# A change to a kernel

A Trainium2 kernel in Tile. Each change is traced through the code before it is run; then its result is given, and at the end why.

## The inputs

From the reference program:

~~~python
D_MODEL = 1024
BATCH = 1
SEQ = 256
DEPTH = 1
HEAD_DIM = 64
N_GROUPS = 4
GROUP_WIDTH = D_MODEL // N_GROUPS
H_FOX = GROUP_WIDTH // HEAD_DIM
H_DIFF = GROUP_WIDTH // HEAD_DIM
DIFF_QK_DIM = HEAD_DIM // 2
H_DSA = GROUP_WIDTH // HEAD_DIM
H_IDX = 4
D_IDX = 64
K_SEL_MAX = 256
CONV_CH = GROUP_WIDTH
CONV_WIDTH = 31
Q_BLOCK = 128
NUM_BUCKETS = 32
MAX_DISTANCE = 128
N_BIAS_HEADS = H_DIFF + H_DSA
N_EXPERTS = 32
TOP_K = 4
D_FF = D_MODEL
SWIGLU_LIMIT = 7.0
SWIGLU_ALPHA = 1.702
FORGET_BIAS_INIT = 4.0
DEEPNORM_ALPHA = (2 * DEPTH) ** 0.25
DEEPNORM_BETA = (8 * DEPTH) ** -0.25
LN_EPS = 1e-5
IN_WIDTHS = (GROUP_WIDTH, GROUP_WIDTH, GROUP_WIDTH, H_FOX,
             GROUP_WIDTH, GROUP_WIDTH, GROUP_WIDTH,
             GROUP_WIDTH, GROUP_WIDTH, GROUP_WIDTH, H_IDX * D_IDX, D_IDX, H_IDX,
             2 * CONV_CH)
N_IN = sum(IN_WIDTHS)
SPLIT_POINTS = tuple(sum(IN_WIDTHS[:i + 1]) for i in range(len(IN_WIDTHS) - 1))
V_SLOTS = (2, 6, 9)
F_SLOT = 3
~~~

The reference program's inputs, by name, type and shape:

~~~text
x: float32 [1, 256, 1024]
rel_bias: float32 [32, 8]
w_in: float32 [1, 1024, 3144]
forget_b: float32 [1, 4]
diff_lambda: float32 [1, 4, 32]
diff_norm_g: float32 [1, 64]
conv_w: float32 [1, 31, 256]
conv_b: float32 [1, 256]
conv_ln_g: float32 [1, 256]
conv_ln_b: float32 [1, 256]
w_out: float32 [1, 1024, 1024]
ln1_g: float32 [1, 1024]
ln1_b: float32 [1, 1024]
router_w: float32 [1, 1024, 32]
router_b: float32 [1, 32]
w_gu: float32 [1, 32, 1024, 2048]
b_gu: float32 [1, 32, 2048]
w_down: float32 [1, 32, 1024, 1024]
b_down: float32 [1, 32, 1024]
ln2_g: float32 [1, 1024]
ln2_b: float32 [1, 1024]
~~~

## The kernel

This version passes the check below.

~~~python
import math
from contextlib import ExitStack
import numpy as np
import concourse.bass as bass
import concourse.tile as tile
from concourse import mybir
from concourse.bass import ds
import concourse._compat as _compat
def _warn_once_fixed(msg, *args, **kwargs):
    pass
_compat.warn_once_per_call_stack = _warn_once_fixed
_compat.log.warn_once_per_call_stack = _warn_once_fixed
try:
    bass.log.warn_once_per_call_stack = _warn_once_fixed
except Exception:
    pass
F32 = mybir.dt.float32
I32 = mybir.dt.int32
AF = mybir.ActivationFunctionType
OP = mybir.AluOpType
AX = mybir.AxisListType
PSUM = bass.MemoryType.PSUM
L, D, E, CAP, SLOTS = 256, 1024, 32, 64, 64
ALPHA = 2 ** 0.25
EPS = 1e-5
LAMBDA_INIT = 0.8 - 0.6 * math.exp(0.0)
NEG = -1e30
BIG = 3e38
RING = 6
SLOT = 4096
_W = (256, 256, 256, 4, 256, 256, 256, 256, 256, 256, 256, 64, 4, 512)
_N = ("fq", "fk", "fv", "ff", "dq", "dk", "dv", "sq", "sk", "sv", "iq", "ik", "iw", "cu")
_OFF = {n: (sum(_W[:i]), w) for i, (n, w) in enumerate(zip(_N, _W))}
CHUNKS = (("iq", "ik", "ik", "iw", "ff"), ("cu",), ("sq", "sk"), ("sv", "fv"), ("fq", "fk"), ("dq", "dk"), ("dv",))
CW = [sum(_OFF[n][1] for n in c) for c in CHUNKS]
_CONST = [("ident", 128), ("tri", 128), ("strict", 128), ("iota", 64), ("causal", 256), ("ones", 128)]
_PAR = [("fb", 4), ("rb", 32), ("lam", 128), ("dng", 64), ("cw", 62), ("cb", 2), ("clg", 2), ("clb", 2),
        ("g1", 8), ("b1", 8), ("rw", 256)]
PK = {}
_o = 0
for _n, _w in _CONST + _PAR:
    PK[_n] = (_o, _w)
    _o += _w
PKW = _o
def _buckets():
    n = np.arange(L)
    nf = np.maximum(n, 1).astype(np.float32)
    large = 16 + (np.log(nf / np.float32(16)) / np.float32(math.log(128 / 16)) * np.float32(16)).astype(np.int32)
    return np.where(n < 16, n, np.minimum(large, 31))
def layout(x, rel_bias, w_in, forget_b, diff_lambda, diff_norm_g, conv_w, conv_b, conv_ln_g, conv_ln_b,
           w_out, ln1_g, ln1_b, router_w, router_b, w_gu, b_gu, w_down, b_down, ln2_g, ln2_b):
    f = np.float32
    A = {}
    A["xt"] = np.ascontiguousarray(x[0].T.reshape(8, 128, L).transpose(1, 0, 2))
    A["xs"] = np.ascontiguousarray(x[0].reshape(2, 128, D).transpose(1, 0, 2))
    for i, c in enumerate(CHUNKS):
        w = np.concatenate([w_in[0][:, _OFF[n][0]:_OFF[n][0] + _OFF[n][1]] for n in c], axis=1)
        A[f"wi{i}"] = np.ascontiguousarray(w.reshape(8, 128, CW[i]).transpose(1, 0, 2)).reshape(128, 8 * CW[i])
    wo = w_out[0].reshape(8, 128, D).transpose(1, 0, 2)
    A["wo0"] = np.ascontiguousarray(wo[:, 4:8]).reshape(128, SLOT)
    A["wo1"] = np.ascontiguousarray(wo[:, 0:4]).reshape(128, SLOT)
    we = np.empty((E, 6, 128, SLOT), f)
    we[:, 0:4].reshape(E, 4, 128, 2, 2, D)[...] = (
        w_gu[0].reshape(E, 4, 2, 128, D, 2).transpose(0, 1, 3, 2, 5, 4))
    we[:, 4:6].reshape(E, 2, 128, 4, D)[...] = w_down[0].reshape(E, 2, 4, 128, D).transpose(0, 1, 3, 2, 4)
    A["we"] = we
    A["bg"] = np.ascontiguousarray(
        b_gu[0].reshape(E, 2, 512, 2).transpose(3, 1, 0, 2).reshape(128, 512))
    A["bd"] = np.concatenate([b_down[0], ln1_g, ln1_b, ln2_g, ln2_b], axis=0)
    i = np.arange(128)
    P = {}
    P["ident"] = (i[:, None] == i[None]).astype(f)
    P["tri"] = (i[:, None] <= i[None]).astype(f)
    P["strict"] = (i[:, None] < i[None]).astype(f)
    P["iota"] = np.broadcast_to(np.arange(1, 65, dtype=f), (128, 64))
    k = np.arange(L)
    P["causal"] = np.where(k[None] <= i[:, None] + 128, 0.0, NEG).astype(f)
    P["ones"] = np.ones((128, 128), f)
    P["fb"] = np.broadcast_to(forget_b, (128, 4))
    P["rb"] = np.broadcast_to(router_b, (128, 32))
    P["lam"] = np.broadcast_to(diff_lambda.reshape(1, 128), (128, 128))
    P["dng"] = np.broadcast_to(diff_norm_g, (128, 64))
    P["cw"] = conv_w[0].T.reshape(2, 128, 31).transpose(1, 0, 2).reshape(128, 62)
    for n, a in (("cb", conv_b), ("clg", conv_ln_g), ("clb", conv_ln_b)):
        P[n] = a[0].reshape(2, 128).T
    P["g1"] = ln1_g[0].reshape(8, 128).T
    P["b1"] = ln1_b[0].reshape(8, 128).T
    P["rw"] = router_w[0].reshape(8, 128, 32).transpose(1, 0, 2).reshape(128, 256)
    A["pk"] = np.ascontiguousarray(np.concatenate([np.asarray(P[n], f) for n, _ in _CONST + _PAR], axis=1))
    dist = i[:, None] + 128 - k[None]
    t5 = rel_bias[_buckets()[np.maximum(dist, 0)]]
    t5 = np.where((dist >= 0)[..., None], t5, f(NEG)).astype(f)
    A["t5"] = np.ascontiguousarray(t5.transpose(0, 2, 1))
    return A
def body(ctx, tc, nc, A, out, dbg=None, cap=CAP):
    pk_p = ctx.enter_context(tc.tile_pool(name="pk", bufs=1))
    ring = ctx.enter_context(tc.tile_pool(name="ring", bufs=RING))
    ps = ctx.enter_context(tc.tile_pool(name="ps", bufs=1, space=PSUM))
    ctx.enter_context(tc.manual_schedule())
    V, S, T, G = nc.vector, nc.scalar, nc.tensor, nc.gpsimd
    def dump(name, t):
        if dbg and name in dbg:
            nc.sync.dma_start(dbg[name], t)
    def bank(tag, shape, name=None):
        return ps.tile(shape, F32, name=name or tag, tag=tag)
    srcs = [(A[f"wi{i}"], 8 * CW[i]) for i in range(len(CHUNKS))] + [(A["wo0"], SLOT), (A["wo1"], SLOT)]
    srcs += [(A["we"][e, c], SLOT) for e in range(E) for c in range(6)]
    tiles = []
    def prefetch():
        n = len(tiles)
        if n < len(srcs):
            src, w = srcs[n]
            t = ring.tile([128, SLOT], F32, name="w", tag="w")
            nc.sync.dma_start(t[:, :w], src)
            tiles.append(t)
    pk = pk_p.tile([128, PKW], F32, name="pkt")
    def par(n, a=None):
        o, w = PK[n]
        return pk[:, o:o + w]
    ident = par("ident")
    z = pk_p.tile([128, 2, D], F32, name="z")
    bg = pk_p.tile([128, 512], F32, name="bg")
    bd = pk_p.tile([36, D], F32, name="bd")
    rwg = pk_p.tile([128, 8, 32], F32, name="rwg")
    R1 = pk_p.tile([128, 2, 32], F32, name="R1")
    gates = pk_p.tile([128, 2, 32], F32, name="gates")
    flag = pk_p.tile([1, 1], I32, name="flag")
    fe = ExitStack()
    fp = fe.enter_context(tc.tile_pool(name="fe", bufs=1))
    fw = fe.enter_context(tc.tile_pool(name="few", bufs=2))
    xt = fp.tile([128, 8, L], F32, name="xt", tag="xt")
    nc.scalar.dma_start(xt, A["xt"])
    prefetch()
    nc.scalar.dma_start(pk, A["pk"])
    for _ in range(RING - 1):
        prefetch()
    t5 = fp.tile([128, 8, L], F32, name="t5", tag="t5")
    nc.gpsimd.dma_start(t5, A["t5"])
    nc.gpsimd.dma_start(bg, A["bg"])
    nc.gpsimd.dma_start(bd, A["bd"])
    half = pk_p.tile([128, 4], F32, name="half")
    V.memset(half, -0.5)
    def rsqrt(t):
        G.tensor_tensor(t, t, half[:, :t.shape[1]], op=OP.pow)
    def wi(i):
        return tiles[i][:, :8 * CW[i]].rearrange("p (k n) -> p k n", k=8)
    nbank = [0]
    def mbank(shape, name):
        t = bank(f"m{nbank[0] % 4}", shape, name)
        nbank[0] += 1
        return t
    def projT(i, c0, nb, dst, scale=1.0, width=128):
        w = wi(i)
        p = mbank([128, nb, L], "pj")
        for b in range(nb):
            for k in range(8):
                T.matmul(p[:, b], w[:, k, c0 + b * 128:c0 + (b + 1) * 128], xt[:, k], start=k == 0, stop=k == 7)
        if dst is not None:
            S.activation(dst, p, AF.Copy, scale=scale)
        return p
    def projR(i, c0, n, dst):
        w = wi(i)
        for tb in range(2):
            p = mbank([128, n], "pr")
            for k in range(8):
                T.matmul(p, xt[:, k, tb * 128:(tb + 1) * 128], w[:, k, c0:c0 + n], start=k == 0, stop=k == 7)
            S.activation(dst[:, tb], p, AF.Copy)
    iq = fp.tile([128, 2, L], F32, name="iq", tag="iq")
    ik = fp.tile([128, 1, L], F32, name="ik")
    iwf = fp.tile([128, 2, 8], F32, name="iwf")
    projT(0, 0, 2, iq)
    projT(0, 256, 1, ik)
    projR(0, 384, 8, iwf)
    prefetch()
    selm = [None, fp.tile([128, L], F32, name="selm1")]
    selm[0] = fp.tile([128, 128], F32, name="selm0")
    iw16 = fp.tile([128, 2, 4], F32, name="iw16")
    V.tensor_scalar(iw16, iwf[:, :, 0:4], 1.0 / 16, None, op0=OP.mult)
    isc = {}
    for qb in (1, 0):
        kl = 128 * (qb + 1)
        R = fw.tile([128, 2, 2, L], F32, name="R", tag="s4")
        pp = [bank(f"r{2 * (1 - qb) + par_}", [128, 2, L], "is") for par_ in range(2)]
        for h in range(4):
            r = slice(64 * (h % 2), 64 * (h % 2) + 64)
            T.matmul(pp[h % 2][:, h // 2, :kl], iq[r, h // 2, qb * 128:qb * 128 + 128], ik[r, 0, :kl],
                     start=True, stop=True)
        for par_ in range(2):
            S.activation(R[:, par_, :, :kl], pp[par_][:, :, :kl], AF.Relu)
        sc = fp.tile([128, L], F32, name=f"isc{qb}")[:, :kl]
        mask = par("causal")[:, L - kl:]
        for h in range(4):
            V.scalar_tensor_tensor(sc, R[:, h % 2, h // 2, :kl], iw16[:, qb, h:h + 1], mask if h == 0 else sc,
                                   op0=OP.mult, op1=OP.add)
        isc[qb] = sc
    def topk(qb):
        sc = isc[qb]
        for r in range(8):
            m8 = fw.tile([128, 8], F32, name="m8", tag="m8")
            V.max(m8, sc)
            V.match_replace(sc, m8, sc, -BIG)
        V.tensor_scalar(selm[qb], sc, -2e38, NEG, op0=OP.is_gt, op1=OP.mult)
    topk(1)
    topk(0)
    dbias = [fp.tile([128, 4, 128], F32, name="dbias0"), fp.tile([128, 4, L], F32, name="dbias1")]
    for qb in (0, 1):
        kl = 128 * (qb + 1)
        for h in range(4):
            G.tensor_tensor(dbias[qb][:, h], t5[:, 4 + h, L - kl:], selm[qb], op=OP.add)
    cga = fp.tile([128, 2, 30 + L], F32, name="cga")
    V.memset(cga[:, :, :30], 0.0)
    pa = projT(1, 0, 2, None)
    pg = projT(1, 256, 2, None)
    sg = fw.tile([128, 2, L], F32, name="sg", tag="s2")
    S.activation(sg, pg, AF.Sigmoid)
    V.tensor_tensor(cga[:, :, 30:], pa, sg, op=OP.mult)
    prefetch()
    cv = fp.tile([128, 2, L], F32, name="cv")
    cw = par("cw").rearrange("p (b j) -> p b j", b=2)
    for b in range(2):
        V.tensor_scalar(cv[:, b], cga[:, b, 0:L], cw[:, b, 0:1], par("cb")[:, b:b + 1], op0=OP.mult, op1=OP.add)
        for j in range(1, 31):
            V.scalar_tensor_tensor(cv[:, b], cga[:, b, j:j + L], cw[:, b, j:j + 1], cv[:, b],
                                   op0=OP.mult, op1=OP.add)
    sq = fp.tile([128, 2, L], F32, name="sq", tag="sq")
    sk = fp.tile([128, 2, L], F32, name="sk", tag="sk")
    projT(2, 0, 2, sq, 0.125)
    projT(2, 256, 2, sk)
    prefetch()
    sfv = fp.tile([128, 2, 512], F32, name="sfv")
    projR(3, 0, 512, sfv)
    prefetch()
    yT = fp.tile([128, 8, L], F32, name="yT")
    mx = fp.tile([128, 4, 2, 4], F32, name="mx")
    sm = fp.tile([128, 4, 2, 4], F32, name="sm")
    def scores64(q, k, qb, extra=None):
        kl = 128 * (qb + 1)
        pp = [bank(f"r{a}", [128, 2, L], "sc") for a in range(2)]
        for h in range(4):
            r = slice(64 * (h % 2), 64 * (h % 2) + 64)
            T.matmul(pp[h % 2][:, h // 2, :kl], q[r, h // 2, qb * 128:qb * 128 + 128], k[r, h // 2, :kl],
                     start=True, stop=extra is None)
            if extra is not None:
                extra(pp[h % 2][:, h // 2, :kl], h, qb)
        return pp
    def softmax(gi, qb, srcs_, biases, nm):
        kl = 128 * (qb + 1)
        Pt = fw.tile([128, nm, L], F32, name="Pt", tag="Pt")
        m = mx[:, gi, qb]
        s = sm[:, gi, qb]
        for i in range(nm):
            V.tensor_tensor_reduce(Pt[:, i, :kl], srcs_[i], biases[i], 1.0, -BIG, OP.add, OP.max, m[:, i:i + 1])
        V.tensor_scalar(m, m, -1.0, None, op0=OP.mult)
        for i in range(nm):
            S.activation(Pt[:, i, :kl], Pt[:, i, :kl], AF.Exp, bias=m[:, i:i + 1], accum_out=s[:, i:i + 1])
        V.reciprocal(s, s)
        return Pt, s
    def transp(Pt, qb, PT):
        if qb == 0:
            p = bank("r2", [128, 4, 128], "tp")
            for h in range(4):
                T.transpose(p[:, h], Pt[:, h, :128], ident)
            S.activation(PT[:, :, 0], p, AF.Copy)
        else:
            for hp in range(2):
                p = bank(f"r{3 - hp}", [128, 2, 2, 128], "tp")
                for a in range(2):
                    for kb in range(2):
                        T.transpose(p[:, a, kb], Pt[:, 2 * hp + a, kb * 128:kb * 128 + 128], ident)
                S.activation(PT[:, 2 * hp:2 * hp + 2, 1:3], p, AF.Copy)
    def attn64(gi, q, k, v, v0, biasf, y0, extra=None):
        PT = fp.tile([128, 4, 3, 128], F32, name="PT", tag="PT")
        for qb in (1, 0):
            kl = 128 * (qb + 1)
            pp = scores64(q, k, qb, extra)
            Pt, s = softmax(gi, qb, [pp[h % 2][:, h // 2, :kl] for h in range(4)],
                            [biasf(h, qb) for h in range(4)], 4)
            for h in range(4):
                V.tensor_scalar(Pt[:, h, :kl], Pt[:, h, :kl], s[:, h:h + 1], None, op0=OP.mult)
            transp(Pt, qb, PT)
        py = bank("r2", [128, 2, L], "py")
        for h in range(4):
            r = slice(64 * (h % 2), 64 * (h % 2) + 64)
            c = v0 + 64 * h
            T.matmul(py[r, h // 2], v[:, 0, c:c + 64], PT[:, h, 0:2], start=True, stop=False)
            T.matmul(py[r, h // 2, 128:], v[:, 1, c:c + 64], PT[:, h, 2], start=False, stop=True)
        S.activation(yT[:, y0:y0 + 2], py, AF.Copy)
    attn64(2, sq, sk, sfv, 0, lambda h, qb: dbias[qb][:, h], 4)
    fq = fp.tile([128, 2, L], F32, name="fq", tag="iq")
    fk = fp.tile([128, 2, L], F32, name="fk")
    projT(4, 0, 2, fq, 0.125)
    projT(4, 256, 2, fk)
    prefetch()
    lf = fp.tile([128, 2, 4], F32, name="lf")
    nlf = fp.tile([128, 2, 4], F32, name="nlf")
    fb = par("fb")[:, None, :].to_broadcast([128, 2, 4])
    V.tensor_tensor(lf, iwf[:, :, 4:8], fb, op=OP.add)
    V.tensor_scalar(nlf, lf, -1.0, None, op0=OP.mult)
    V.tensor_tensor(lf, lf, nlf, op=OP.min)
    S.activation(lf, lf, AF.Exp)
    S.activation(lf, lf, AF.Ln, bias=1.0)
    V.scalar_tensor_tensor(nlf, nlf, 0.0, lf, op0=OP.max, op1=OP.add)
    tri = par("tri")
    triw = fp.tile([128, L], F32, name="triw")
    V.tensor_copy(triw[:, :128], tri)
    V.memset(triw[:, 128:], 1.0)
    def decay(o, h, qb):
        kl = 128 * (qb + 1)
        T.matmul(o, nlf[:, 0, h:h + 1].to_broadcast([128, 128]), triw[:, :kl], start=False, stop=qb == 0)
        if qb:
            T.matmul(o[:, 128:], nlf[:, 1, h:h + 1].to_broadcast([128, 128]), tri, start=False, stop=True)
    attn64(0, fq, fk, sfv, 256, lambda h, qb: par("causal")[:, L - 128 * (qb + 1):], 0, decay)
    dq = fp.tile([128, 2, L], F32, name="dq", tag="sq")
    dk = fp.tile([128, 2, L], F32, name="dk", tag="sk")
    dv = fp.tile([128, 2, 256], F32, name="dv")
    projT(5, 0, 2, dq, 32 ** -0.5)
    projT(5, 256, 2, dk)
    prefetch()
    projR(6, 0, 256, dv)
    prefetch()
    lt = fp.tile([128, 2, 32], F32, name="lt")
    lam4 = par("lam").rearrange("p (a b c) -> p a b c", a=2, b=2)
    V.tensor_tensor(lt, lam4[:, :, 0], lam4[:, :, 1], op=OP.mult)
    ls = fp.tile([128, 2], F32, name="ls")
    V.tensor_reduce(ls, lt, AX.X, OP.add)
    S.activation(ls, ls, AF.Exp)
    nlam = fp.tile([128, 1], F32, name="nlam")
    V.tensor_tensor(nlam, ls[:, 1:2], ls[:, 0:1], op=OP.subtract)
    V.tensor_scalar(nlam, nlam, -LAMBDA_INIT, None, op0=OP.add)
    dng = fp.tile([128, 64], F32, name="dng")
    V.tensor_scalar(dng, par("dng"), 1.0 - LAMBDA_INIT, None, op0=OP.mult)
    PT = fp.tile([128, 4, 3, 128], F32, name="PTd", tag="PT")
    for qb in (1, 0):
        kl = 128 * (qb + 1)
        pp = [bank(f"r{a}", [128, 2, L], "ds") for a in range(4)]
        for hp in range(2):
            for a in range(4):
                r = slice(32 * a, 32 * a + 32)
                T.matmul(pp[a][:, hp, :kl], dq[r, hp, qb * 128:qb * 128 + 128], dk[r, hp, :kl], start=True, stop=True)
        Pd = fw.tile([128, 4, L], F32, name="Pd", tag="s4")
        for hp in range(2):
            Pt, s = softmax(1 + 2 * hp, qb, [pp[a][:, hp, :kl] for a in range(4)],
                            [t5[:, 2 * hp + a // 2, L - kl:] for a in range(4)], 4)
            s2 = s.rearrange("p (h m) -> p h m", m=2)[:, :, 1]
            V.tensor_scalar(s2, s2, nlam, None, op0=OP.mult)
            for j in range(2):
                d = Pd[:, 2 * hp + j, :kl]
                V.tensor_scalar(d, Pt[:, 2 * j, :kl], s[:, 2 * j:2 * j + 1], None, op0=OP.mult)
                V.scalar_tensor_tensor(d, Pt[:, 2 * j + 1, :kl], s[:, 2 * j + 1:2 * j + 2], d, op0=OP.mult, op1=OP.add)
        transp(Pd, qb, PT)
        py = bank("r1", [128, 4, 64], "pyd")
        for h in range(4):
            for kb in range(qb + 1):
                T.matmul(py[:, h], PT[:, h, qb + kb], dv[:, kb, 64 * h:64 * h + 64], start=kb == 0, stop=kb == qb)
        yd = fw.tile([128, 4, 64], F32, name="yd", tag="s2")
        y2 = fw.tile([128, 4, 64], F32, name="y2", tag="s2")
        rs = fw.tile([128, 4], F32, name="rs", tag="rs")
        S.activation(yd, py, AF.Copy)
        V.tensor_tensor(y2, yd, yd, op=OP.mult)
        V.tensor_reduce(rs, y2, AX.X, OP.add)
        V.tensor_scalar(rs, rs, 1.0 / 64, EPS, op0=OP.mult, op1=OP.add)
        rsqrt(rs)
        V.tensor_tensor(yd, yd, rs[:, :, None].to_broadcast([128, 4, 64]), op=OP.mult)
        V.tensor_tensor(yd, yd, dng[:, None, :].to_broadcast([128, 4, 64]), op=OP.mult)
        p = bank("r0", [128, 2, 128], "tyd")
        for a in range(2):
            T.transpose(p[:, a], yd[:, 2 * a:2 * a + 2].rearrange("p a b -> p (a b)"), ident)
        S.activation(yT[:, 2:4, qb * 128:qb * 128 + 128], p, AF.Copy)
    pz = bank("r1", [128, 2, 2, 128], "pz")
    for tb in range(2):
        pc = bank(f"r{2 + tb}", [128, 2, 128], "pc")
        for b in range(2):
            T.transpose(pc[:, b], cv[:, b, tb * 128:tb * 128 + 128], ident)
        st = fw.tile([128, 6], F32, name="st", tag="st")
        mv = fw.tile([128, 2], F32, name="mv", tag="mv")
        V.bn_stats(st, pc.rearrange("p a b -> p (a b)"))
        V.bn_aggr(mv, st)
        V.tensor_scalar(mv[:, 1:2], mv[:, 1:2], EPS, None, op0=OP.add)
        rsqrt(mv[:, 1:2])
        cz = fw.tile([128, 2, 128], F32, name="cz", tag="cz")
        V.tensor_scalar(cz, pc, mv[:, 0:1], mv[:, 1:2], op0=OP.subtract, op1=OP.mult)
        for b in range(2):
            T.transpose(pz[:, b, tb], cz[:, b], ident)
    for b in range(2):
        cs = fw.tile([128, L], F32, name="cs", tag="s2")
        cl = fw.tile([128, L], F32, name="cl", tag="s2")
        src = pz[:, b].rearrange("p a b -> p (a b)")
        S.activation(cl, src, AF.Identity, bias=par("clb")[:, b:b + 1], scale=par("clg")[:, b:b + 1])
        S.activation(cs, src, AF.Sigmoid, bias=par("clb")[:, b:b + 1], scale=par("clg")[:, b:b + 1])
        V.tensor_tensor(yT[:, 6 + b], cl, cs, op=OP.mult)
    dump("yT", yT)
    xs = fp.tile([128, 2, D], F32, name="xs", tag="xt")
    nc.scalar.dma_start(xs, A["xs"])
    mix = [[bank(f"m{2 * tb + n}", [128, 512], "mix") for n in range(2)] for tb in range(2)]
    order = (4, 5, 6, 7, 0, 1, 2, 3)
    for tb in range(2):
        for i, k in enumerate(order):
            w = tiles[7 + i // 4].rearrange("p (k n) -> p k n", k=4)
            for n in range(2):
                T.matmul(mix[tb][n], yT[:, k, tb * 128:tb * 128 + 128], w[:, i % 4, n * 512:n * 512 + 512],
                         start=i == 0, stop=i == 7)
    prefetch()
    prefetch()
    V.tensor_tensor(rwg, par("rw").rearrange("p (k e) -> p k e", k=8),
                    par("g1")[:, :, None].to_broadcast([128, 8, 32]), op=OP.mult)
    def layernorm_stats(v, tb):
        st = fw2.tile([128, 2, 6], F32, name="lst", tag="lst")
        mv = fw2.tile([128, 2], F32, name="lmv", tag="lmv")
        for n in range(2):
            V.bn_stats(st[:, n], v[:, n * 512:n * 512 + 512])
        V.bn_aggr(mv, st)
        V.tensor_scalar(mv[:, 1:2], mv[:, 1:2], EPS, None, op0=OP.add)
        rsqrt(mv[:, 1:2])
        return mv
    fw2 = pk_p
    zT = fp.tile([128, 8, L], F32, name="zT", tag="t5")
    pl = [bank("r0", [128, 32], "pl0"), bank("r1", [128, 32], "pl1")]
    rw = par("rw").rearrange("p (k e) -> p k e", k=8)
    for tb in range(2):
        for k in range(8):
            T.matmul(pl[tb], par("b1")[:, k:k + 1].to_broadcast([128, 128]), rw[:, k], start=k == 0, stop=False)
    for tb in range(2):
        for n in range(2):
            V.scalar_tensor_tensor(z[:, tb, n * 512:n * 512 + 512], xs[:, tb, n * 512:n * 512 + 512], ALPHA,
                                   mix[tb][n], op0=OP.mult, op1=OP.add)
        mv = layernorm_stats(z[:, tb], tb)
        V.tensor_scalar(z[:, tb], z[:, tb], mv[:, 0:1], mv[:, 1:2], op0=OP.subtract, op1=OP.mult)
        for g in range(2):
            p = bank(f"r{2 + g}", [128, 4, 128], "zt")
            for a in range(4):
                k = 4 * g + a
                T.transpose(p[:, a], z[:, tb, k * 128:k * 128 + 128], ident)
            S.activation(zT[:, 4 * g:4 * g + 4, tb * 128:tb * 128 + 128], p, AF.Copy)
        for k in range(8):
            T.matmul(pl[tb], zT[:, k, tb * 128:tb * 128 + 128], rwg[:, k], start=False, stop=k == 7)
    lg = fp.tile([128, 2, 36], F32, name="lg")
    lr = fp.tile([128, 2, 36], F32, name="lr")
    m8 = fp.tile([128, 2, 8], F32, name="rm8")
    m4 = fp.tile([128, 2, 8], F32, name="rm4")
    sel = fp.tile([128, 2, 32], F32, name="sel")
    gs = fp.tile([128, 2], F32, name="gs")
    nm = fp.tile([128, 2], F32, name="nm")
    V.memset(lg[:, :, 32:], BIG)
    V.memset(m4[:, :, 4:], BIG)
    for tb in range(2):
        V.tensor_tensor(lg[:, tb, :32], pl[tb], par("rb"), op=OP.add)
        V.max(m8[:, tb], lg[:, tb, :32])
        V.tensor_copy(m4[:, tb, :4], m8[:, tb, :4])
        V.match_replace(lr[:, tb], m4[:, tb], lg[:, tb], -BIG)
        V.tensor_scalar(sel[:, tb], lr[:, tb, :32], -2e38, None, op0=OP.is_lt)
        V.tensor_scalar(nm[:, tb:tb + 1], m8[:, tb, 0:1], -1.0, None, op0=OP.mult)
        S.activation(gates[:, tb], lg[:, tb, :32], AF.Exp, bias=nm[:, tb:tb + 1])
    V.tensor_tensor(gates, gates, sel, op=OP.mult)
    V.tensor_reduce(gs, gates, AX.X, OP.add)
    V.reciprocal(gs, gs)
    V.tensor_tensor(gates, gates, gs[:, :, None].to_broadcast([128, 2, 32]), op=OP.mult)
    pr = [bank("r2", [128, 32], "pr0"), bank("r3", [128, 32], "pr1")]
    T.matmul(pr[0], par("strict"), sel[:, 0], start=True, stop=True)
    T.matmul(pr[1], par("ones"), sel[:, 0], start=True, stop=False)
    T.matmul(pr[1], par("strict"), sel[:, 1], start=False, stop=True)
    for tb in range(2):
        V.scalar_tensor_tensor(R1[:, tb], pr[tb], 1.0, sel[:, tb], op0=OP.add, op1=OP.mult)
    dump("z", z)
    dump("R1", R1)
    dump("gates", gates)
    fe.close()
    mo = ctx.enter_context(tc.tile_pool(name="mo", bufs=1))
    mw = ctx.enter_context(tc.tile_pool(name="mw", bufs=2))
    iota = par("iota")
    R1m = mo.tile([128, 2, 32], F32, name="R1m")
    if cap == CAP:
        R1m = R1
    else:
        V.scalar_tensor_tensor(R1m, R1, cap + 0.5, R1, op0=OP.is_lt, op1=OP.mult)
    fm = mo.tile([128, 1], F32, name="fm")
    V.tensor_reduce(fm, R1.rearrange("p a b -> p (a b)"), AX.X, OP.max)
    gT = mo.tile([32, L], F32, name="gT")
    acc = [[bank(f"m{2 * tb + n}", [128, 512], "acc") for n in range(2)] for tb in range(2)]
    def build_P(e0, ne):
        P = mw.tile([128, 2, 4, SLOTS], F32, name="P", tag="P")[:, :, :ne]
        PG = mw.tile([128, 2, 4, 2, SLOTS], F32, name="PG", tag="PG")[:, :, :ne]
        for tb in range(2):
            V.tensor_tensor(P[:, tb], iota[:, None, :].to_broadcast([128, ne, SLOTS]),
                            R1m[:, tb, e0:e0 + ne, None].to_broadcast([128, ne, SLOTS]), op=OP.is_equal)
        for tb in range(2):
            V.tensor_tensor(PG[:, tb], P[:, tb, :, None, :].to_broadcast([128, ne, 2, SLOTS]),
                            gates[:, tb, e0:e0 + ne, None, None].to_broadcast([128, ne, 2, SLOTS]), op=OP.mult)
        return P, PG
    def gather(P, ne, XG, pair, tag):
        p = bank(tag, [128, 2, 4 * SLOTS], "ga")[:, :, :ne * SLOTS]
        for a in range(2):
            k = 2 * pair + a
            for tb in range(2):
                T.matmul(p[:, a], z[:, tb, k * 128:k * 128 + 128], P[:, tb].rearrange("p a b -> p (a b)"),
                         start=tb == 0, stop=tb == 1)
        for a in range(2):
            k = 2 * pair + a
            S.activation(XG[:, k].rearrange("p a b -> p (a b)"), p[:, a], AF.Identity, bias=par("b1")[:, k:k + 1],
                         scale=par("g1")[:, k:k + 1])
    def bias_mm(g, u, onehot):
        for q in range(4):
            o = (g if q < 2 else u)[64 * (q % 2):64 * (q % 2) + 64]
            T.matmul(o, onehot(q), bg[32 * q:32 * q + 32], start=True, stop=False, skip_group_check=True)
    def gate_up(g, u, w, xg, ch):
        w = w.rearrange("p (k q n) -> p k q n", k=2, q=4)
        for a in range(2):
            k = 2 * ch + a
            for q in range(4):
                o = (g if q < 2 else u)[64 * (q % 2):64 * (q % 2) + 64]
                T.matmul(o, xg(k), w[:, a, q], start=False, stop=k == 7, skip_group_check=True)
    def act(g, u):
        gc = mw.tile([128, 512], F32, name="gc", tag="gc")
        sg = mw.tile([128, 512], F32, name="sg", tag="sgm")
        uc = mw.tile([128, 512], F32, name="uc", tag="uc")
        V.tensor_scalar(gc, g, 7.0, None, op0=OP.min)
        S.activation(sg, gc, AF.Sigmoid, scale=1.702)
        V.tensor_scalar(uc, u, 7.0, -7.0, op0=OP.min, op1=OP.max)
        V.scalar_tensor_tensor(uc, uc, 1.0, gc, op0=OP.add, op1=OP.mult)
        V.tensor_tensor(uc, uc, sg, op=OP.mult)
        return uc
    def h_trans(h):
        p = bank("r2", [128, 4, 128], "ht")
        for j in range(4):
            T.transpose(p[:, j], h[:, j * 128:j * 128 + 128], ident)
        hT = mw.tile([128, 4, 128], F32, name="hT", tag="hT")
        S.activation(hT, p, AF.Copy)
        return hT
    def down(y, w, hT, c):
        w = w.rearrange("p (k n) -> p k n", k=4)
        for j in range(4):
            for n in range(2):
                T.matmul(y[64 * n:64 * n + 64], hT[:, j, 64 * c:64 * c + 64], w[:, j, n * 512:n * 512 + 512],
                         start=(c == 0 and j == 0), stop=(c == 1 and j == 3), skip_group_check=True)
    def pg_trans(PG, j):
        p = bank("r2", [128, 2, 128], "pgt")
        for tb in range(2):
            T.transpose(p[:, tb], PG[:, tb, j].rearrange("p a b -> p (a b)"), ident)
        t = mw.tile([128, 2, 128], F32, name="pgT", tag="pgT")
        S.activation(t, p, AF.Copy)
        return t
    def scatter(acc_, pgT, ys, start, stop):
        for tb in range(2):
            for n in range(2):
                T.matmul(acc_[tb][n], pgT[64 * n:64 * n + 64, tb], ys[64 * n:64 * n + 64], start=start, stop=stop,
                         skip_group_check=True)
    groups = [2, 2] + [4] * 7
    g0 = [sum(groups[:i]) for i in range(len(groups))]
    PGs, XGs = {}, {}
    def start_group(gi):
        P, PG = build_P(g0[gi], groups[gi])
        PGs[gi] = PG
        XG = mw.tile([128, 8, 4, SLOTS], F32, name="XG", tag="XG")[:, :, :groups[gi]]
        XGs[gi] = XG
        return P
    P = start_group(0)
    for pair in range(4):
        gather(P, groups[0], XGs[0], pair, f"r{2 + pair % 2}")
    pt = bank("r1", [32, L], "gt")
    for tb in range(2):
        T.transpose(pt[:, tb * 128:tb * 128 + 128], gates[:, tb], ident)
    S.activation(gT, pt, AF.Copy)
    for tb in range(2):
        for n in range(2):
            T.matmul(acc[tb][n], gT[:, tb * 128:tb * 128 + 128], bd[0:32, n * 512:n * 512 + 512], start=True, stop=False,
                     skip_group_check=True)
    g2 = mo.tile([128, D], F32, name="g2")
    b2 = mo.tile([128, D], F32, name="b2")
    ax = mo.tile([128, 2, D], F32, name="ax")
    def rows(j, dst, scale=1.0):
        for n in range(2):
            p = bank("r3", [128, 512], "rw")
            T.matmul(p, ident[0:36, 32 + j:33 + j].to_broadcast([36, 128]), bd[:, n * 512:n * 512 + 512],
                     start=True, stop=True)
            S.activation(dst[:, n * 512:n * 512 + 512], p, AF.Copy, scale=scale)
    def residual():
        rows(0, g2, ALPHA)
        rows(1, b2, ALPHA)
        for tb in range(2):
            G.tensor_tensor(ax[:, tb], z[:, tb], g2, op=OP.mult)
            G.tensor_tensor(ax[:, tb], ax[:, tb], b2, op=OP.add)
    def overflow_flag():
        p = bank("r3", [1, 128], "fl")
        T.transpose(p, fm, ident)
        fv = mo.tile([1, 1], F32, name="fv")
        V.tensor_reduce(fv, p, AX.X, OP.max)
        V.tensor_copy(flag, fv)
    e = 0
    pend = None
    for gi, ne in enumerate(groups):
        nxt = None
        for j in range(ne):
            g = bank("r0", [128, 512], "g")
            u = bank("r1", [128, 512], "u")
            base = 9 + 6 * e
            bias_mm(g, u, lambda q: ident[32 * q:32 * q + 32, 32 * q + e:32 * q + e + 1].to_broadcast([32, 64]))
            for c in range(4):
                gate_up(g, u, tiles[base + c], lambda k: XGs[gi][:, k, j], c)
                prefetch()
                if c == 0 and pend is not None:
                    scatter(acc, *pend, False, False)
                    pend = None
                if c == 1:
                    pgT = pg_trans(PGs[gi], j)
                if c == 2 and e == 4:
                    residual()
                if c == 2 and e == 5:
                    overflow_flag()
                if c == 2 and e == 24:
                    rows(2, g2)
                    rows(3, b2)
            h = act(g, u)
            if gi + 1 < len(groups):
                if j == 0:
                    nxt = start_group(gi + 1)
                for pair in range(4 * j // ne, 4 * (j + 1) // ne):
                    gather(nxt, groups[gi + 1], XGs[gi + 1], pair, "r3")
            hT = h_trans(h)
            y = bank("r3", [128, 512], "y")
            for c in range(2):
                down(y, tiles[base + 4 + c], hT, c)
                prefetch()
            ys = mw.tile([128, 512], F32, name="ys", tag="ys")
            S.activation(ys, y, AF.Copy)
            pend = (pgT, ys)
            e += 1
    scatter(acc, *pend, False, True)
    o = mo.tile([128, 2, D], F32, name="o")
    def finish(tb):
        mv = layernorm_stats(ax[:, tb], tb)
        V.scalar_tensor_tensor(o[:, tb], ax[:, tb], mv[:, 0:1], g2, op0=OP.subtract, op1=OP.mult)
        V.scalar_tensor_tensor(o[:, tb], o[:, tb], mv[:, 1:2], b2, op0=OP.mult, op1=OP.add)
        nc.sync.dma_start(out[0, tb * 128:tb * 128 + 128], o[:, tb])
    def add_acc(acc_, tb):
        for n in range(2):
            V.tensor_tensor(ax[:, tb, n * 512:n * 512 + 512], ax[:, tb, n * 512:n * 512 + 512], acc_[tb][n], op=OP.add)
    for tb in range(2):
        add_acc(acc, tb)
        finish(tb)
    over = nc.values_load(flag, min_val=0, max_val=L)
    with tc.If(over > cap):
        with tc.For_i(0, E, 1) as i:
            wt = []
            for c in range(6):
                t = ring.tile([128, SLOT], F32, name="w", tag="w")
                nc.sync.dma_start(t, A["we"][ds(i, 1), c].rearrange("o p n -> p (o n)"))
                wt.append(t)
            r1 = mw.tile([128, 2, 1], F32, name="r1e", tag="r1e")
            ge = mw.tile([128, 2, 1], F32, name="gee", tag="gee")
            oh = mw.tile([128, 4], F32, name="ohe", tag="ohe")
            V.tensor_copy(r1, R1[:, :, ds(i, 1)])
            V.tensor_copy(ge, gates[:, :, ds(i, 1)])
            V.tensor_copy(oh, ident.rearrange("p (q e) -> p q e", q=4)[:, :, ds(i, 1)].rearrange("p q o -> p (q o)"))
            for r0 in range(cap, L, SLOTS):
                rs = mw.tile([128, 2, 1], F32, name="rse", tag="rse")
                V.tensor_scalar(rs, r1, float(-r0), None, op0=OP.add)
                P = mw.tile([128, 2, 4, SLOTS], F32, name="P", tag="P")[:, :, :1]
                PG = mw.tile([128, 2, 4, 2, SLOTS], F32, name="PG", tag="PG")[:, :, :1]
                for tb in range(2):
                    V.tensor_scalar(P[:, tb, 0], iota, rs[:, tb], None, op0=OP.is_equal)
                    V.tensor_scalar(PG[:, tb, 0], P[:, tb, 0:1].to_broadcast([128, 2, SLOTS]), ge[:, tb], None, op0=OP.mult)
                XG = mw.tile([128, 8, 4, SLOTS], F32, name="XG", tag="XG")[:, :, :1]
                for pair in range(4):
                    gather(P, 1, XG, pair, "r3")
                g = bank("r0", [128, 512], "g")
                u = bank("r1", [128, 512], "u")
                bias_mm(g, u, lambda q: oh[32 * q:32 * q + 32, q:q + 1].to_broadcast([32, 64]))
                for c in range(4):
                    gate_up(g, u, wt[c], lambda k: XG[:, k, 0], c)
                pgT = pg_trans(PG, 0)
                hT = h_trans(act(g, u))
                y = bank("r3", [128, 512], "y")
                for c in range(2):
                    down(y, wt[4 + c], hT, c)
                ys = mw.tile([128, 512], F32, name="ys", tag="ys")
                S.activation(ys, y, AF.Copy)
                acc2 = [[bank(f"m{2 * tb + n}", [128, 512], "acc") for n in range(2)] for tb in range(2)]
                scatter(acc2, pgT, ys, True, True)
                for tb in range(2):
                    add_acc(acc2, tb)
        for tb in range(2):
            finish(tb)
_OUTS = [((1, L, D), "float32")]
def kernel(**inputs):
    import concourse.bacc as _bacc
    import concourse.tile as _tile
    from concourse.bass_utils import run_bass_kernel_spmd as _run
    arrays = layout(**{n: np.asarray(a) for n, a in inputs.items()})
    nc = _bacc.Bacc("TRN2", target_bir_lowering=False, num_devices=1)
    A = {}
    feed = {}
    for n, a in arrays.items():
        feed[f"in_{n}_dram"] = a
        A[n] = nc.dram_tensor(f"in_{n}_dram", a.shape, mybir.dt.from_np(a.dtype), kind="ExternalInput").ap()
    out = nc.dram_tensor("out_0_dram", _OUTS[0][0], F32, kind="ExternalOutput").ap()
    with _tile.TileContext(nc) as tc:
        with ExitStack() as ctx:
            body(ctx, tc, nc, A, out)
    r = _run(nc, [feed], core_ids=[0])
    return r.results[0]["out_0_dram"]
~~~

## The check

Each version is built for the chip and then run in the instruction-level simulator with its race detector on. The run must end, and the outputs must be finite and agree with the reference within bounds. A version can fail by a data race, a semaphore race, a deadlock, NaN or inf, wrong values, a read of memory that it has not written, or a refusal by the build. The simulator fills memory that was never written with NaN and refuses most reads of bytes that still belong to an earlier tile. Tile gives a tile its slot at its first write; tiles of one tag take their slots in the order in which the code first writes them, while other ready work may be reordered; a deadlock over slots is found when the kernel is built.

## Change 1, to the kernel above

~~~diff
--- before.py
+++ after.py
@@ -20,13 +20,14 @@
 OP = mybir.AluOpType
 AX = mybir.AxisListType
 PSUM = bass.MemoryType.PSUM
-L, D, E, CAP, SLOTS = 256, 1024, 32, 64, 64
+PE, DVE, ACT = mybir.EngineType.PE, mybir.EngineType.DVE, mybir.EngineType.Activation
+L, D, E, SLOTS = 256, 1024, 32, 64
 ALPHA = 2 ** 0.25
 EPS = 1e-5
 LAMBDA_INIT = 0.8 - 0.6 * math.exp(0.0)
 NEG = -1e30
 BIG = 3e38
-RING = 6
+RING = 7
 SLOT = 4096
 _W = (256, 256, 256, 4, 256, 256, 256, 256, 256, 256, 256, 64, 4, 512)
 _N = ("fq", "fk", "fv", "ff", "dq", "dk", "dv", "sq", "sk", "sv", "iq", "ik", "iw", "cu")
@@ -92,7 +93,7 @@
     t5 = np.where((dist >= 0)[..., None], t5, f(NEG)).astype(f)
     A["t5"] = np.ascontiguousarray(t5.transpose(0, 2, 1))
     return A
-def body(ctx, tc, nc, A, out, dbg=None, cap=CAP):
+def body(ctx, tc, nc, A, out, dbg=None):
     pk_p = ctx.enter_context(tc.tile_pool(name="pk", bufs=1))
     ring = ctx.enter_context(tc.tile_pool(name="ring", bufs=RING))
     ps = ctx.enter_context(tc.tile_pool(name="ps", bufs=1, space=PSUM))
@@ -118,13 +119,12 @@
         o, w = PK[n]
         return pk[:, o:o + w]
     ident = par("ident")
-    z = pk_p.tile([128, 2, D], F32, name="z")
     bg = pk_p.tile([128, 512], F32, name="bg")
     bd = pk_p.tile([36, D], F32, name="bd")
     rwg = pk_p.tile([128, 8, 32], F32, name="rwg")
     R1 = pk_p.tile([128, 2, 32], F32, name="R1")
     gates = pk_p.tile([128, 2, 32], F32, name="gates")
-    flag = pk_p.tile([1, 1], I32, name="flag")
+    cnt = pk_p.tile([1, E], I32, name="cnt")
     fe = ExitStack()
     fp = fe.enter_context(tc.tile_pool(name="fe", bufs=1))
     fw = fe.enter_context(tc.tile_pool(name="few", bufs=2))
@@ -172,14 +172,12 @@
     projT(0, 256, 1, ik)
     projR(0, 384, 8, iwf)
     prefetch()
-    selm = [None, fp.tile([128, L], F32, name="selm1")]
-    selm[0] = fp.tile([128, 128], F32, name="selm0")
     iw16 = fp.tile([128, 2, 4], F32, name="iw16")
     V.tensor_scalar(iw16, iwf[:, :, 0:4], 1.0 / 16, None, op0=OP.mult)
     isc = {}
     for qb in (1, 0):
         kl = 128 * (qb + 1)
-        R = fw.tile([128, 2, 2, L], F32, name="R", tag="s4")
+        R = fp.tile([128, 2, 2, L], F32, name="R", tag="s4")
         pp = [bank(f"r{2 * (1 - qb) + par_}", [128, 2, L], "is") for par_ in range(2)]
         for h in range(4):
             r = slice(64 * (h % 2), 64 * (h % 2) + 64)
@@ -199,14 +197,14 @@
             m8 = fw.tile([128, 8], F32, name="m8", tag="m8")
             V.max(m8, sc)
             V.match_replace(sc, m8, sc, -BIG)
-        V.tensor_scalar(selm[qb], sc, -2e38, NEG, op0=OP.is_gt, op1=OP.mult)
+        V.tensor_scalar(sc, sc, -2e38, NEG, op0=OP.is_gt, op1=OP.mult)
+    topk(0)
     topk(1)
-    topk(0)
-    dbias = [fp.tile([128, 4, 128], F32, name="dbias0"), fp.tile([128, 4, L], F32, name="dbias1")]
+    dbias = [fp.tile([128, 4, 128], F32, name="dbias0"), t5[:, 4:8]]
     for qb in (0, 1):
         kl = 128 * (qb + 1)
         for h in range(4):
-            G.tensor_tensor(dbias[qb][:, h], t5[:, 4 + h, L - kl:], selm[qb], op=OP.add)
+            G.tensor_tensor(dbias[qb][:, h], t5[:, 4 + h, L - kl:], isc[qb], op=OP.add)
     cga = fp.tile([128, 2, 30 + L], F32, name="cga")
     V.memset(cga[:, :, :30], 0.0)
     pa = projT(1, 0, 2, None)
@@ -269,7 +267,7 @@
                         T.transpose(p[:, a, kb], Pt[:, 2 * hp + a, kb * 128:kb * 128 + 128], ident)
                 S.activation(PT[:, 2 * hp:2 * hp + 2, 1:3], p, AF.Copy)
     def attn64(gi, q, k, v, v0, biasf, y0, extra=None):
-        PT = fp.tile([128, 4, 3, 128], F32, name="PT", tag="PT")
+        PT = pk_p.tile([128, 4, 3, 128], F32, name="PT", tag="z")
         for qb in (1, 0):
             kl = 128 * (qb + 1)
             pp = scores64(q, k, qb, extra)
@@ -329,7 +327,7 @@
     V.tensor_scalar(nlam, nlam, -LAMBDA_INIT, None, op0=OP.add)
     dng = fp.tile([128, 64], F32, name="dng")
     V.tensor_scalar(dng, par("dng"), 1.0 - LAMBDA_INIT, None, op0=OP.mult)
-    PT = fp.tile([128, 4, 3, 128], F32, name="PTd", tag="PT")
+    PT = pk_p.tile([128, 4, 3, 128], F32, name="PTd", tag="z")
     for qb in (1, 0):
         kl = 128 * (qb + 1)
         pp = [bank(f"r{a}", [128, 2, L], "ds") for a in range(4)]
@@ -337,7 +335,7 @@
             for a in range(4):
                 r = slice(32 * a, 32 * a + 32)
                 T.matmul(pp[a][:, hp, :kl], dq[r, hp, qb * 128:qb * 128 + 128], dk[r, hp, :kl], start=True, stop=True)
-        Pd = fw.tile([128, 4, L], F32, name="Pd", tag="s4")
+        Pd = fp.tile([128, 4, L], F32, name="Pd", tag="s4")
         for hp in range(2):
             Pt, s = softmax(1 + 2 * hp, qb, [pp[a][:, hp, :kl] for a in range(4)],
                             [t5[:, 2 * hp + a // 2, L - kl:] for a in range(4)], 4)
@@ -413,6 +411,7 @@
         rsqrt(mv[:, 1:2])
         return mv
     fw2 = pk_p
+    z = pk_p.tile([128, 2, D], F32, name="z", tag="z")
     zT = fp.tile([128, 8, L], F32, name="zT", tag="t5")
     pl = [bank("r0", [128, 32], "pl0"), bank("r1", [128, 32], "pl1")]
     rw = par("rw").rearrange("p (k e) -> p k e", k=8)
@@ -460,6 +459,10 @@
     T.matmul(pr[1], par("strict"), sel[:, 1], start=False, stop=True)
     for tb in range(2):
         V.scalar_tensor_tensor(R1[:, tb], pr[tb], 1.0, sel[:, tb], op0=OP.add, op1=OP.mult)
+    pn = bank("r0", [1, E], "pn")
+    for tb in range(2):
+        T.matmul(pn, par("ones")[:, 0:1], sel[:, tb], start=tb == 0, stop=tb == 1)
+    V.tensor_copy(cnt, pn)
     dump("z", z)
     dump("R1", R1)
     dump("gates", gates)
@@ -467,21 +470,14 @@
     mo = ctx.enter_context(tc.tile_pool(name="mo", bufs=1))
     mw = ctx.enter_context(tc.tile_pool(name="mw", bufs=2))
     iota = par("iota")
-    R1m = mo.tile([128, 2, 32], F32, name="R1m")
-    if cap == CAP:
-        R1m = R1
-    else:
-        V.scalar_tensor_tensor(R1m, R1, cap + 0.5, R1, op0=OP.is_lt, op1=OP.mult)
-    fm = mo.tile([128, 1], F32, name="fm")
-    V.tensor_reduce(fm, R1.rearrange("p a b -> p (a b)"), AX.X, OP.max)
     gT = mo.tile([32, L], F32, name="gT")
     acc = [[bank(f"m{2 * tb + n}", [128, 512], "acc") for n in range(2)] for tb in range(2)]
     def build_P(e0, ne):
-        P = mw.tile([128, 2, 4, SLOTS], F32, name="P", tag="P")[:, :, :ne]
+        P = mo.tile([128, 2, 4, SLOTS], F32, name="P", tag="P")[:, :, :ne]
         PG = mw.tile([128, 2, 4, 2, SLOTS], F32, name="PG", tag="PG")[:, :, :ne]
         for tb in range(2):
             V.tensor_tensor(P[:, tb], iota[:, None, :].to_broadcast([128, ne, SLOTS]),
-                            R1m[:, tb, e0:e0 + ne, None].to_broadcast([128, ne, SLOTS]), op=OP.is_equal)
+                            R1[:, tb, e0:e0 + ne, None].to_broadcast([128, ne, SLOTS]), op=OP.is_equal)
         for tb in range(2):
             V.tensor_tensor(PG[:, tb], P[:, tb, :, None, :].to_broadcast([128, ne, 2, SLOTS]),
                             gates[:, tb, e0:e0 + ne, None, None].to_broadcast([128, ne, 2, SLOTS]), op=OP.mult)
@@ -508,21 +504,23 @@
             for q in range(4):
                 o = (g if q < 2 else u)[64 * (q % 2):64 * (q % 2) + 64]
                 T.matmul(o, xg(k), w[:, a, q], start=False, stop=k == 7, skip_group_check=True)
-    def act(g, u):
-        gc = mw.tile([128, 512], F32, name="gc", tag="gc")
-        sg = mw.tile([128, 512], F32, name="sg", tag="sgm")
-        uc = mw.tile([128, 512], F32, name="uc", tag="uc")
+    def act(g, u, uc=None):
+        gc = mo.tile([128, 512], F32, name="gc", tag="gc")
+        sg = mo.tile([128, 512], F32, name="sg", tag="sgm")
+        if uc is None:
+            uc = mw.tile([128, 512], F32, name="uc", tag="uc")
         V.tensor_scalar(gc, g, 7.0, None, op0=OP.min)
         S.activation(sg, gc, AF.Sigmoid, scale=1.702)
         V.tensor_scalar(uc, u, 7.0, -7.0, op0=OP.min, op1=OP.max)
         V.scalar_tensor_tensor(uc, uc, 1.0, gc, op0=OP.add, op1=OP.mult)
         V.tensor_tensor(uc, uc, sg, op=OP.mult)
         return uc
-    def h_trans(h):
+    def h_trans(h, hT=None):
         p = bank("r2", [128, 4, 128], "ht")
         for j in range(4):
             T.transpose(p[:, j], h[:, j * 128:j * 128 + 128], ident)
-        hT = mw.tile([128, 4, 128], F32, name="hT", tag="hT")
+        if hT is None:
+            hT = mo.tile([128, 4, 128], F32, name="hT", tag="hT")
         S.activation(hT, p, AF.Copy)
         return hT
     def down(y, w, hT, c):
@@ -531,11 +529,12 @@
             for n in range(2):
                 T.matmul(y[64 * n:64 * n + 64], hT[:, j, 64 * c:64 * c + 64], w[:, j, n * 512:n * 512 + 512],
                          start=(c == 0 and j == 0), stop=(c == 1 and j == 3), skip_group_check=True)
-    def pg_trans(PG, j):
+    def pg_trans(PG, j, t=None):
         p = bank("r2", [128, 2, 128], "pgt")
         for tb in range(2):
             T.transpose(p[:, tb], PG[:, tb, j].rearrange("p a b -> p (a b)"), ident)
-        t = mw.tile([128, 2, 128], F32, name="pgT", tag="pgT")
+        if t is None:
+            t = mw.tile([128, 2, 128], F32, name="pgT", tag="pgT")
         S.activation(t, p, AF.Copy)
         return t
     def scatter(acc_, pgT, ys, start, stop):
@@ -578,12 +577,38 @@
         for tb in range(2):
             G.tensor_tensor(ax[:, tb], z[:, tb], g2, op=OP.mult)
             G.tensor_tensor(ax[:, tb], ax[:, tb], b2, op=OP.add)
-    def overflow_flag():
-        p = bank("r3", [1, 128], "fl")
-        T.transpose(p, fm, ident)
-        fv = mo.tile([1, 1], F32, name="fv")
-        V.tensor_reduce(fv, p, AX.X, OP.max)
-        V.tensor_copy(flag, fv)
+    XGx = mo.tile([128, 8, SLOTS], F32, name="XGx")
+    hTx = [mo.tile([128, 4, 128], F32, name=f"hTx{p}") for p in range(3)]
+    pgTx = [mo.tile([128, 2, 128], F32, name=f"pgTx{p}") for p in range(3)]
+    Px = mo.tile([128, 2, 1, SLOTS], F32, name="Px")
+    PGx = mo.tile([128, 2, 1, 2, SLOTS], F32, name="PGx")
+    ysx = mo.tile([128, 512], F32, name="ysx")
+    def extra_up(e, base, n, onehot, p=1):
+        with tc.If(n > p * SLOTS):
+            for tb in range(2):
+                V.tensor_scalar(Px[:, tb, 0], iota, float(p * SLOTS), R1[:, tb, e:e + 1], op0=OP.add, op1=OP.is_equal)
+                V.tensor_scalar(PGx[:, tb, 0], Px[:, tb].to_broadcast([128, 2, SLOTS]), gates[:, tb, e:e + 1], None,
+                                op0=OP.mult)
+            for pair in range(4):
+                gather(Px, 1, XGx[:, :, None], pair, f"r{2 + pair % 2}")
+            g = bank("r0", [128, 512], "g")
+            u = bank("r1", [128, 512], "u")
+            bias_mm(g, u, onehot)
+            for c in range(4):
+                gate_up(g, u, tiles[base + c], lambda k: XGx[:, k], c)
+            pg_trans(PGx, 0, pgTx[p - 1])
+            h_trans(act(g, u, ysx), hTx[p - 1])
+            if p < 3:
+                extra_up(e, base, n, onehot, p + 1)
+    def extra_down(base, n, p=1):
+        with tc.If(n > p * SLOTS):
+            y = bank("r3", [128, 512], "y")
+            for c in range(2):
+                down(y, tiles[base + 4 + c], hTx[p - 1], c)
+            S.activation(ysx, y, AF.Copy)
+            scatter(acc, pgTx[p - 1], ysx, False, False)
+            if p < 3:
+                extra_down(base, n, p + 1)
     e = 0
     pend = None
     for gi, ne in enumerate(groups):
@@ -592,10 +617,11 @@
             g = bank("r0", [128, 512], "g")
             u = bank("r1", [128, 512], "u")
             base = 9 + 6 * e
-            bias_mm(g, u, lambda q: ident[32 * q:32 * q + 32, 32 * q + e:32 * q + e + 1].to_broadcast([32, 64]))
+            onehot = lambda q: ident[32 * q:32 * q + 32, 32 * q + e:32 * q + e + 1].to_broadcast([32, 64])
+            n = nc.values_load(cnt[:, e:e + 1], engines=(PE, DVE, ACT), min_val=0, max_val=L)
+            bias_mm(g, u, onehot)
             for c in range(4):
                 gate_up(g, u, tiles[base + c], lambda k: XGs[gi][:, k, j], c)
-                prefetch()
                 if c == 0 and pend is not None:
                     scatter(acc, *pend, False, False)
                     pend = None
@@ -603,8 +629,6 @@
                     pgT = pg_trans(PGs[gi], j)
                 if c == 2 and e == 4:
                     residual()
-                if c == 2 and e == 5:
-                    overflow_flag()
                 if c == 2 and e == 24:
                     rows(2, g2)
                     rows(3, b2)
@@ -614,17 +638,22 @@
                     nxt = start_group(gi + 1)
                 for pair in range(4 * j // ne, 4 * (j + 1) // ne):
                     gather(nxt, groups[gi + 1], XGs[gi + 1], pair, "r3")
+            extra_up(e, base, n, onehot)
+            for c in range(4):
+                prefetch()
             hT = h_trans(h)
             y = bank("r3", [128, 512], "y")
             for c in range(2):
                 down(y, tiles[base + 4 + c], hT, c)
-                prefetch()
             ys = mw.tile([128, 512], F32, name="ys", tag="ys")
             S.activation(ys, y, AF.Copy)
             pend = (pgT, ys)
+            extra_down(base, n)
+            for c in range(2):
+                prefetch()
             e += 1
     scatter(acc, *pend, False, True)
-    o = mo.tile([128, 2, D], F32, name="o")
+    o = z
     def finish(tb):
         mv = layernorm_stats(ax[:, tb], tb)
         V.scalar_tensor_tensor(o[:, tb], ax[:, tb], mv[:, 0:1], g2, op0=OP.subtract, op1=OP.mult)
@@ -636,49 +665,6 @@
     for tb in range(2):
         add_acc(acc, tb)
         finish(tb)
-    over = nc.values_load(flag, min_val=0, max_val=L)
-    with tc.If(over > cap):
-        with tc.For_i(0, E, 1) as i:
-            wt = []
-            for c in range(6):
-                t = ring.tile([128, SLOT], F32, name="w", tag="w")
-                nc.sync.dma_start(t, A["we"][ds(i, 1), c].rearrange("o p n -> p (o n)"))
-                wt.append(t)
-            r1 = mw.tile([128, 2, 1], F32, name="r1e", tag="r1e")
-            ge = mw.tile([128, 2, 1], F32, name="gee", tag="gee")
-            oh = mw.tile([128, 4], F32, name="ohe", tag="ohe")
-            V.tensor_copy(r1, R1[:, :, ds(i, 1)])
-            V.tensor_copy(ge, gates[:, :, ds(i, 1)])
-            V.tensor_copy(oh, ident.rearrange("p (q e) -> p q e", q=4)[:, :, ds(i, 1)].rearrange("p q o -> p (q o)"))
-            for r0 in range(cap, L, SLOTS):
-                rs = mw.tile([128, 2, 1], F32, name="rse", tag="rse")
-                V.tensor_scalar(rs, r1, float(-r0), None, op0=OP.add)
-                P = mw.tile([128, 2, 4, SLOTS], F32, name="P", tag="P")[:, :, :1]
-                PG = mw.tile([128, 2, 4, 2, SLOTS], F32, name="PG", tag="PG")[:, :, :1]
-                for tb in range(2):
-                    V.tensor_scalar(P[:, tb, 0], iota, rs[:, tb], None, op0=OP.is_equal)
-                    V.tensor_scalar(PG[:, tb, 0], P[:, tb, 0:1].to_broadcast([128, 2, SLOTS]), ge[:, tb], None, op0=OP.mult)
-                XG = mw.tile([128, 8, 4, SLOTS], F32, name="XG", tag="XG")[:, :, :1]
-                for pair in range(4):
-                    gather(P, 1, XG, pair, "r3")
-                g = bank("r0", [128, 512], "g")
-                u = bank("r1", [128, 512], "u")
-                bias_mm(g, u, lambda q: oh[32 * q:32 * q + 32, q:q + 1].to_broadcast([32, 64]))
-                for c in range(4):
-                    gate_up(g, u, wt[c], lambda k: XG[:, k, 0], c)
-                pgT = pg_trans(PG, 0)
-                hT = h_trans(act(g, u))
-                y = bank("r3", [128, 512], "y")
-                for c in range(2):
-                    down(y, wt[4 + c], hT, c)
-                ys = mw.tile([128, 512], F32, name="ys", tag="ys")
-                S.activation(ys, y, AF.Copy)
-                acc2 = [[bank(f"m{2 * tb + n}", [128, 512], "acc") for n in range(2)] for tb in range(2)]
-                scatter(acc2, pgT, ys, True, True)
-                for tb in range(2):
-                    add_acc(acc2, tb)
-        for tb in range(2):
-            finish(tb)
 _OUTS = [((1, L, D), "float32")]
 def kernel(**inputs):
     import concourse.bacc as _bacc
~~~

### Trace

1. The hunks, in order.
- Constants: `PE, DVE, ACT` added, `CAP` dropped, `RING` 6→7.
- `pk_p`: early `z` removed; `flag` becomes `cnt` [1,32] I32.
- `selm` removed; `R` moves to `fp`, tag `s4`, one slot.
- `topk` masks `sc` in place; `dbias[1]` is `t5[:, 4:8]`.
- `PT` and `PTd` move to `pk_p` tag `z`; `Pd` to `fp` tag `s4`.
- `z` is created later on tag `z`.
- `pn` on bank `r0` counts tokens per expert into `cnt`.
- `R1m`, `fm` removed; `P`, `gc`, `sg`, `hT` move to `mo` (one slot); helpers accept a destination.
- New `XGx`, `hTx`, `pgTx`, `Px`, `PGx`, `ysx`; nested `If` blocks `extra_up`, `extra_down`.
- Expert loop: `values_load`, prefetches moved after the `If` blocks.
- `o = z`; the overflow loop is removed.

2. SBUF in the front phase, bytes per partition, each tile rounded to 32. The Trainium skill, "SBUF — State Buffer", gives about 208 KiB usable, 212992.
- Ring: 7×16384 = 114688.
- `pk_p`: pk 1400×4 = 5600, z 8192, bg 2048, bd 4096, rwg 1024, R1 and gates 512, cnt 128, half/lst/lmv 128: 21728.
- `fp`: xt, t5, yT 24576; s4, sfv 8192; iq, dbias0, cv, sq, sk, fk, dv 14336; ik, isc1, isc0, triw 4096; cga 2304; small tiles 2016: 55520.
- `fw`: 2×(Pt 4096 + s2 2048 + cz 1024 + 128) = 14592.
- Total 206528, leaving about 6,300.

3. SBUF after `fe.close()`.
- `mo`: gT 1024; P, gc, sgm, hT 8192; g2, b2, ax 16384; XGx 2048; hTx 6144; pgTx 3072; Px 512; PGx 1024; ysx 2048: 40448.
- `mw`: 2×(PG 4096 + XG 8192 + uc 2048 + pgT 1024 + ys 2048) = 34816.
- 114688 + 21728 + 40448 + 34816 = 211680, which is about 1,200 under the usable about 208 KiB. It fits against an approximate limit, narrowly.
- PSUM tags stay `m0`–`m3`, `r0`–`r3`: eight banks.

4. Can the ring stall? Seven initial prefetches give tiles 0–6. One follows each use of tiles 0–6 (tiles 7–13), and two follow the `mix` matmuls (14, 15). Expert 0 has base 9 and needs 9–14, all issued. After `extra_up`, tiles 16–19 take the slots of 9–12, whose last readers are the `gate_up` calls inside the `If` just above. After `extra_down`, 20–21 take those of 13–14. Expert 16, base 105, starts with tiles up to 111 issued and needs 105–110. Expert 31, base 195, needs 195–200, and `len(srcs)` is 201. Every slot's readers are written before the DMA that reuses it, so no cycle forms.

5. One-slot tags in the front. `s4`: `R` for qb=1 is last read by the four `scalar_tensor_tensor` ops before `R` for qb=0 is written by the Relu. `Pd` for qb=1 is last read in `transp(Pd, qb, PT)` before the next trip. Tag `z`: DSA `PT`, fox `PT`, `PTd` (6144 bytes each), then `z` (8192). `PTd` is last read by the `py` matmuls; `z` is first written after `mix`, both `tb` halves before any gather. The lifetimes follow one another.

6. Does the in-place `dbias[1]` spoil qb=0? `for qb in (0, 1)` reads `t5[:, 4 + h, 128:]` into `dbias0` first, then overwrites `t5[:, 4 + h]` at the same offsets it reads. Both are tile accesses that Tile tracks, on the same partitions. The differential attention reads `t5[:, 2 * hp + a // 2]`, heads 0–3, untouched. `isc[qb]` now holds the mask that `selm` held, with width `kl`. The values are the same as before.

7. `cnt`. `pn` takes `r0` after `pl[0]` was read into `lg`. Ones [128,1] against `sel[:, tb]` gives [1,32], `start` on tb=0. The copy writes an exact integer to I32 in SBUF, and it precedes every `values_load`.

8. PSUM slots at entry to `extra_up`. `r0` and `r1` hold `g`, `u`, last read in `act`. `r2` held `pgt`, copied at c==1. `r3` held the gathers (in the last group the previous expert's `y`), already copied. `h_trans(h)` is placed after the block, so `r2` is free. `gc` and `sg` are finished once `uc` is formed. The outer `h` sits in `mw` tag `uc`, while the block passes `ysx` as `uc`, so `h` survives. The outer `pgT` likewise, since the block writes `pgTx`. At `extra_down`, `r3` was released by `S.activation(ys, y, AF.Copy)`.

9. Values in the blocks. For p=1, `(iota + 64) == R1` selects ranks 65–128; p=2 gives 129–192 and p=3 gives 193–256. The main pass covers 1–64, and `R1` is 0 for unselected tokens. With n=70 only p=1 runs; with n=30 none does. `Px[:, tb]` [128,1,64] broadcasts to [128,2,64]; `XGx[:, k]` is [128,64], as `gate_up` needs. `extra_down` tests the same `n > p * SLOTS`, so `hTx[p - 1]` and `pgTx[p - 1]` are read only where the same expert's `extra_up` wrote them. `ysx` is rewritten from `y` before `scatter`. No unwritten bytes are read in either branch outcome.

10. Does the conditional `scatter(acc, ..., False, False)` add? The Trainium skill, "PSUM — Partial Sum Buffer", says a matmul without `first_mm` adds where the bit is set. The `gT` matmuls with `start=True` set all 512 columns of `m0`–`m3`, and no later start touches those banks. The two row halves n=0,1 go to different banks. The sum does not depend on the order against `pend`.

11. Names. The loop's new `n` is not rebound: `rows`, `down` and `scatter` have their own local `n`. `onehot` is called while `e` still has its value. `o = z`: `finish` reads `ax`, `g2`, `b2`; the last readers of `z` are `residual()` and the gathers in `extra_up` of expert 31, all earlier in the code and tracked on the same tile. The removed loop takes its own DMAs and the second `finish` with it; `cap`, `flag` and `fm` have no remaining user.

12. The builder side. The blocks use only `T`, `V` and `S`, matching `engines=(PE, DVE, ACT)`. The sync queue's prefetches depend on PE reads inside a branch that may be skipped, and `XGx`, `hTx` and the rest are first written inside an `If` and live across later ones. The lines that lower `If` and `values_load` are not printed, and the Trainium skill does not say how waits cross a skipped branch.

13. Weighing. No printed line gives a certain fault. The possible ones, in the order they would be met: a refusal at build, over the margin of about 1,200 bytes or the 192 `If` blocks on three engines; then a slot deadlock or semaphore race at the branch edges. The riskiest new access is the branch reading `tiles[base + c]` while the ring refills; these reads are tile accesses that Tile tracks. The forecast is a pass, with moderate confidence.

Verdict before the run: it passes the check (chance of passing: 55 in 100).

### Result

The version passed the check.

## Why change 1 passed

A near version deadlocked:

~~~text
DeadlockException: Deadlock detected!
Tile w_1461 (needed by I-1462, InstDMACopy from kernel.py::115) is waiting for a slot of tag 'w' (without tag= or offset=, a tile's tag is its name) of pool 'ring' (bufs=7); all of that tag's slots are held by w_386, w_409, w_523, w_658, w_680, w_918, w_920.
Tile uc_1271 (needed by I-1194, BassTileConditionalBlock from kernel.py::586) is waiting for a slot of tag 'uc' (without tag= or offset=, a tile's tag is its name) of pool 'mw' (bufs=2); only 1 of that tag's slots is held (by uc_1167), but this control-flow block can't start until as many are free as its body uses.
[cut]
~~~

From that version to this one:

~~~diff
--- before.py
+++ after.py
@@ -505,8 +505,9 @@
                 o = (g if q < 2 else u)[64 * (q % 2):64 * (q % 2) + 64]
                 T.matmul(o, xg(k), w[:, a, q], start=False, stop=k == 7, skip_group_check=True)
-    def act(g, u):
+    def act(g, u, uc=None):
         gc = mo.tile([128, 512], F32, name="gc", tag="gc")
         sg = mo.tile([128, 512], F32, name="sg", tag="sgm")
-        uc = mw.tile([128, 512], F32, name="uc", tag="uc")
+        if uc is None:
+            uc = mw.tile([128, 512], F32, name="uc", tag="uc")
         V.tensor_scalar(gc, g, 7.0, None, op0=OP.min)
         S.activation(sg, gc, AF.Sigmoid, scale=1.702)
@@ -597,5 +598,5 @@
                 gate_up(g, u, tiles[base + c], lambda k: XGx[:, k], c)
             pg_trans(PGx, 0, pgTx[p - 1])
-            h_trans(act(g, u), hTx[p - 1])
+            h_trans(act(g, u, ysx), hTx[p - 1])
             if p < 3:
                 extra_up(e, base, n, onehot, p + 1)
~~~

The tightest place is slot supply at the entry of `extra_up`. The outer `h` is a `uc` tile of `mw` (bufs=2), and its only reader, `h_trans(h)`, is written after the block, so one slot stays held across it.

The rule comes from the message: a control-flow block "can't start until as many are free as its body uses". In the near version, `act(g, u)` inside the nested blocks took `uc` tiles at p=1, 2 and 3. With `uc_1167` (the outer `h`: outside the blocks only the main pass makes `uc` tiles) held, one slot was free, too few for block I-1194. The ring wait of `w_1461` is likely a consequence: it needs a weight slot still to be read by `gate_up` inside that block. A deadlock that Tile finds while building gives no program, so nothing reached a chip.

`h_trans(act(g, u, ysx), hTx[p - 1])` keeps this version right: the block takes no `uc` tile. The `mw.tile(...)` line survives under `if uc is None`, reached only by the main pass. Before the change, `act` ran in an `If` only after every outer `h` was consumed. Of the tags the block still takes, `gc`, `sgm` and `r0`–`r3` have their outer readers before it.

The result does not show whether any expert exceeded 64 tokens. The chip is not run.

The trace in hindsight. Step 8 found the deciding line for the wrong reason: it read `ysx` as protection against overwriting `h`, while the near run shows a slot deadlock at block entry. Its check that `r0`–`r3`, `gc` and `sg` are free at entry covers the same rule for those tags. The totals recount to 206528 and 211680 bytes, 201 sources and 192 `If` blocks. Step 13 named the ring refill as riskiest; `uc` was the nearer risk. Step 12 rested on unprinted `If` lowering, and steps 2–3 on an approximate limit. The result settles space, the build and slot supply, but not the values of a taken branch.

To carry over. When a change calls a tile-allocating helper inside a Tile `If`, nested levels included, list every tag the body takes. For each tag, check how many slots are still held by outer tiles whose readers come after the block.
